# A change to a kernel

A Trainium2 kernel in raw Bass. Each change is traced through the code before it is run; then its result is given, and at the end why.

## The inputs

From the reference program:

~~~python
D_MODEL = 1024
BATCH = 1
SEQ = 256
DEPTH = 2
CHUNK = 64
Q_BLOCK = 128
EPS = 1e-6
N_MOD = 6
MLA_HEADS = 8
MLA_NOPE = 64
MLA_ROPE = 32
MLA_V = 64
Q_LORA = 256
KV_LORA = 128
ROPE_BASE = 10000.0
SB_HEADS = 8
SB_HEAD_DIM = 64
MLA_WIDTH = MLA_HEADS * MLA_V
SB_WIDTH = SB_HEADS * SB_HEAD_DIM
MIX_WIDTH = MLA_WIDTH + SB_WIDTH
IN_COLS = Q_LORA + KV_LORA + MLA_ROPE + 3 * SB_WIDTH
SPLIT_POINTS = (Q_LORA, Q_LORA + KV_LORA, Q_LORA + KV_LORA + MLA_ROPE,
                Q_LORA + KV_LORA + MLA_ROPE + SB_WIDTH,
                Q_LORA + KV_LORA + MLA_ROPE + 2 * SB_WIDTH)
D_FF = 2560
N_EXPERTS = 8
TOP_K = 2
D_FF_EXPERT = 3584
N_DENSE = (DEPTH + 1) // 2
N_MOE = DEPTH // 2
kernel_name = 'hymba_mla_stickbreaking_moe_adaln_chunk_causal'
_drawn_inputs = setup_inputs
def setup_inputs(seed: int = 0) -> dict:
    key = jax.random.key(seed)
    ks = jax.random.split(key, 24)
    f32 = jnp.float32
    def nrm(k, shape, scale):
        return jax.random.normal(k, shape, f32) * scale
    def gain(k, shape):
        return 1.0 + 0.1 * jax.random.normal(k, shape, f32)
    offset = jax.random.randint(ks[2], (BATCH, 1), 0, 64) * CHUNK
    positions = (offset + jnp.arange(SEQ, dtype=jnp.int32)[None, :]).astype(jnp.int32)
    return {
        'x': nrm(ks[0], (BATCH, SEQ, D_MODEL), 1.0),
        'c': nrm(ks[1], (BATCH, D_MODEL), 1.0),
        'positions': positions,
        'w_ada': nrm(ks[3], (DEPTH, D_MODEL, N_MOD * D_MODEL), 0.5 * D_MODEL ** -0.5),
        'b_ada': nrm(ks[4], (DEPTH, N_MOD * D_MODEL), 0.02),
        'g_mix': gain(ks[5], (DEPTH, D_MODEL)),
        'g_ffn': gain(ks[6], (DEPTH, D_MODEL)),
        'w_in': nrm(ks[7], (DEPTH, D_MODEL, IN_COLS), D_MODEL ** -0.5),
        'g_q_lat': gain(ks[8], (DEPTH, Q_LORA)),
        'w_uq': nrm(ks[9], (DEPTH, Q_LORA, MLA_HEADS * (MLA_NOPE + MLA_ROPE)), Q_LORA ** -0.5),
        'g_kv_lat': gain(ks[10], (DEPTH, KV_LORA)),
        'w_ukv': nrm(ks[11], (DEPTH, KV_LORA, MLA_HEADS * (MLA_NOPE + MLA_V)), KV_LORA ** -0.5),
        'g_grp_mla': gain(ks[12], (DEPTH, MLA_WIDTH)),
        'g_grp_sb': gain(ks[13], (DEPTH, SB_WIDTH)),
        'w_out': nrm(ks[14], (DEPTH, MIX_WIDTH, D_MODEL), MIX_WIDTH ** -0.5),
        'w_ff_gate': nrm(ks[15], (N_DENSE, D_MODEL, D_FF), D_MODEL ** -0.5),
        'w_ff_up': nrm(ks[16], (N_DENSE, D_MODEL, D_FF), D_MODEL ** -0.5),
        'w_ff_down': nrm(ks[17], (N_DENSE, D_FF, D_MODEL), D_FF ** -0.5),
        'w_router': nrm(ks[18], (N_MOE, D_MODEL, N_EXPERTS), D_MODEL ** -0.5),
        'b_router': nrm(ks[19], (N_MOE, N_EXPERTS), 0.01),
        'w_ex_gate': nrm(ks[20], (N_MOE, N_EXPERTS, D_MODEL, D_FF_EXPERT), D_MODEL ** -0.5),
        'w_ex_up': nrm(ks[21], (N_MOE, N_EXPERTS, D_MODEL, D_FF_EXPERT), D_MODEL ** -0.5),
        'w_ex_down': nrm(ks[22], (N_MOE, N_EXPERTS, D_FF_EXPERT, D_MODEL), D_FF_EXPERT ** -0.5),
        'g_final': gain(ks[23], (D_MODEL,)),
    }
def setup_inputs(seed=0):
    import zlib
    import numpy as np
    out = dict(_drawn_inputs(seed))
    spreads = {}
    factors = {'g_q_lat': 3.918, 'b_router': 7.861}
    for name, (base, spread) in spreads.items():
        noise = np.random.default_rng([zlib.crc32(name.encode()), seed]).standard_normal(out[name].shape)
        drawn = base * np.exp(spread * noise) if base else spread * noise
        out[name] = __import__('jax').numpy.asarray(drawn.astype(out[name].dtype))
    for name, factor in factors.items():
        out[name] = (out[name] * factor).astype(out[name].dtype)
    return out
~~~

## The kernel

This version passes the check below. Parts that the changes do not touch are left out, as marked.

~~~python
import math
from contextlib import ExitStack
from itertools import islice
import numpy as np
import concourse.bass as bass
from concourse import mybir
ALU = mybir.AluOpType
ACT = mybir.ActivationFunctionType
AX = mybir.AxisListType
F32 = mybir.dt.float32
F32R = mybir.dt.float32r
I32 = mybir.dt.int32
U32 = mybir.dt.uint32
P = 128
# ... lines 15 to 21 left out
HALF = 64
# ... lines 23 to 29 left out
def trunk_kernel(nc, x_in, c_in, positions, w_ada, b_ada, g_mix, g_ffn, w_in, g_q_lat, w_uq, g_kv_lat,
                 w_ukv, g_grp_mla, g_grp_sb, w_out, w_ff_gate, w_ff_up, w_ff_down, w_router, b_router,
                 w_ex_gate, w_ex_up, w_ex_down, g_final, out):
    L, D, _ = w_ada.shape
    T = x_in.shape[1]
    G = T // P
    KD = D // P
# ... lines 37 to 46 left out
    FC, EC = FF // 512, FE // 512
# ... lines 48 to 56 left out
        use = "pool" if (l, c) in POOL_SUMS else "dve"
# ... lines 58 to 171 left out
    TOGETHER = [tuple(range(c, min(c + 2, EC))) for c in range(0, EC, 2)]
# ... lines 173 to 176 left out
        for s, cs in enumerate(TOGETHER):
# ... lines 178 to 201 left out
    def by_row_pairs(v):
        return v.rearrange("p (a q k) -> p a k q", a=2, k=2)
    def in_blocks(v):
        return v.rearrange("p (a k q) -> p a k q", a=2, k=2)
    with ExitStack() as ctx:
        def sb(name, shape, dt=F32, where=None):
            return (where or ctx).enter_context(nc.sbuf_tensor(name, shape, dt))
        def sem(name):
            return ctx.enter_context(nc.semaphore(name))
        bank = [ctx.enter_context(nc.psum_tensor(f"bank{i}", [P, 512], F32)) for i in range(8)]
        lows = ExitStack()
        raw_low = sb("raw_low", [P, RAW, UNIT], F32R, where=lows)
        lows.close()
        raw = sb("raw", [P, RAW, UNIT])
        w_hi = sb("w_hi", [P, SPLIT, UNIT], F32R)
        landing = ExitStack()
        w_raw = sb("w_raw", [P, SPLIT, UNIT], where=landing)
        landing.close()
        w_lo = sb("w_lo", [P, SPLIT, UNIT], F32R)
        unused = ExitStack()
        pool_sum = sb("pool_sum", [P, 8, 512], where=unused)
        unused.close()
        fifth_hi = sb("fifth_hi", [P, UNIT], F32R)
        fifth_in = ExitStack()
        fifth_raw = sb("fifth_raw", [P, UNIT], where=fifth_in)
        fifth_in.close()
        fifth_lo = sb("fifth_lo", [P, UNIT], F32R)
        x = sb("x", [P, G, D])
        y = sb("y", [P, G, D])
# ... lines 231 to 236 stand in the diff
        early = ExitStack()
        q_t = sb("q_t", [QW, H, T], where=early)
        k_t = sb("k_t", [QW, H, T], where=early)
        early.close()
        late = ExitStack()
        more_hi = sb("more_hi", [P, UNIT], F32R, where=late)
        more_in = ExitStack()
        more_raw = sb("more_raw", [P, UNIT], where=more_in)
        more_in.close()
        more_lo = sb("more_lo", [P, UNIT], F32R, where=late)
        late.close()
        h_hi = sb("h_hi", [P, KD, T], F32R)
# ... lines 249 to 254 stand in the diff
        chunked = sb("chunked", [P, T])
        shift = sb("shift", [P, P], F32R)
        slot_no = sb("slot_no", [P, P])
        cols1 = sb("cols1", [P, P])
        cols2 = sb("cols2", [P, 32])
        mod = sb("mod", [P, L, 2, 2, KD])
        modt = sb("modt", [P, 2, KD])
# ... lines 262 to 265 left out
        summed = ExitStack()
        g_low = sb("g_low", [P, 2, 512], F32R, where=summed)
        u_low = sb("u_low", [P, 2, 512], F32R, where=summed)
        summed.close()
        ring_sum = sb("ring_sum", [P, 2, 512])
        final_gain = sb("final_gain", [P, D])
        wr = sb("wr", [P, KD, E])
# ... lines 273 to 304 left out
        hfn = sb("hfn", [P, KD, T], where=norm_only)
        norm_only.close()
        ff_sum = sb("ff_sum", [P, 6, 512], where=ffn)
        ffn.close()
        moe = ExitStack()
        general = ExitStack()
        acc = sb("acc", [P, G, D], where=general)
        general.close()
        second = ExitStack()
        second_ahead = sb("second_ahead", [P, UNIT], where=second)
        second.close()
        second_below = ExitStack()
        second_low = sb("second_low", [P, UNIT], F32R, where=second_below)
        second_below.close()
        routed = ExitStack()
        ys_hi = sb("ys_hi", [P, D], F32R, where=routed)
        ys_lo = sb("ys_lo", [P, D], F32R, where=routed)
        routed.close()
        hfm = sb("hfm", [P, KD, T], where=moe)
        e_act = sb("e_act", [P, 2, 512], where=moe)
# ... lines 325 to 331 stand in the diff
        first_ahead = sb("first_ahead", [P, UNIT], where=first)
        first.close()
        first_below = ExitStack()
        first_low = sb("first_low", [P, UNIT], F32R, where=first_below)
        first_below.close()
        scattered = ExitStack()
        gated_row = sb("gated_row", [P, 4, 512], where=scattered)
# ... lines 339 to 346 stand in the diff
        topf = sb("topf", [P, G, 8], where=moe)
        hot = sb("hot", [P, G, 2, E], where=moe)
        tw = sb("tw", [P, G, 4], where=moe)
        chosen = sb("chosen", [P, G, E], where=moe)
        comb = sb("comb", [P, G, E], where=moe)
        place = sb("place", [P, 2 * E + 1, COLS], where=moe)
        order_i = sb("order_i", [P, E], I32, where=moe)
        now = sb("now", [P, 4], where=moe)
        now_s = sb("now_s", [P, 4], where=moe)
        w_slot = sb("w_slot", [P, 2], where=moe)
        w_before = sb("w_before", [P, G], where=moe)
        full = sb("full", [P, 1], where=moe)
        full_i = sb("full_i", [P, 1], I32, where=moe)
        moe.close()
        pre = ExitStack()
# ... lines 362 to 387 left out
        cs_ready = sem("cs_ready"); w_done = sem("w_done"); stick_done = sem("stick_done"); pv_done = sem("pv_done")
# ... lines 389 to 399 left out
        place_done = sem("place_done"); order_ready = sem("order_ready"); shift_ready = sem("shift_ready")
        gate_kept = sem("gate_kept"); up_kept = sem("up_kept"); gate_added = sem("gate_added"); up_added = sem("up_added"); fsilu = sem("fsilu")
        fact_done = sem("fact_done"); f_tp = sem("f_tp"); fhi_done = sem("fhi_done"); flo_done = sem("flo_done")
# ... lines 403 to 405 left out
        hgs_ready = sem("hgs_ready"); hgs_high = sem("hgs_high"); hgs_done = sem("hgs_done")
# ... lines 407 to 437 left out
        def pair_in(n):
            if n in ahead_no:
                return ahead_in[ahead_no.index(n)], 16
            i, turn = place_of(n) % PAIR_RING, place_of(n) // PAIR_RING
# ... lines 442 to 447 stand in the diff
                return ff_sum[:, i, :]
            return pool_sum[:, i, :] if i < 8 else final_gain[:, (i - 8) * 512:(i - 7) * 512]
# ... lines 450 to 560 left out
        def _(pool):
# ... lines 562 to 604 left out
            for i in range(2):
                half = slice(i * RH, (i + 1) * RH)
# ... lines 607 to 609 left out
            pool.tensor_copy(shift[:, 0:HALF], ident[:, HALF:P]).then_inc(shift_ready, 1)
            pool.tensor_scalar(shift[:, HALF:P], ident[:, HALF:P], 0.0, None, ALU.mult).then_inc(shift_ready, 1)
            pool.wait_ge(cols_done, 1)
            for j, n in enumerate(units_of["pool"]):
# ... lines 614 to 616 left out
                for k in range(4):
# ... lines 618 to 620 left out
                    else:
                        done = 8 * i + 4 * half + k
                        pool.wait_ge(pool_sums, done)
                        pool.tensor_scalar(pool_sum[:, 5, :], w[:, k, :], ck, None, ALU.mult).then_inc(pool_terms, 1)
# ... lines 625 to 630 stand in the diff
            def link(ins):
                ins.then_inc(act_own, 1)
                own[0] += 1
                act_e.wait_ge(act_own, own[0])
            def hi(s):
# ... lines 636 to 640 left out
                act_e.activation(w_hi[:, s % SPLIT, 0:words], raw[:, n % RAW, 0:words], ACT.Copy).then_inc(hi_done, 1)
# ... lines 642 to 663 left out
            def evacuate(m, dst, gain, shift, ks=KD):
                for k in range(ks):
# ... lines 666 to 668 left out
                    if shift is None:
                        act_e.activation(dst[:, k, :], src, ACT.Copy, scale=gain(k)).then_inc(hf_done, 1)
                    else:
                        act_e.activation(dst[:, k, :], src, ACT.Identity, bias=shift(k), scale=gain(k)).then_inc(hf_done, 1)
            def hi_of(src, dst, landed, raw_at, used_at):
                act_e.wait_ge(landed, raw_at)
                act_e.wait_ge(split_used, used_at)
                act_e.activation(dst, src, ACT.Copy).then_inc(hi_done, 1)
# ... lines 677 to 682 left out
            act_e.activation(rows2[0:8, :], rows2[0:8, :], ACT.Silu).then_inc(c_silu, 1)
# ... lines 684 to 692 left out
            for l in range(L):
# ... lines 694 to 697 left out
                if l == 0:
# ... lines 699 to 704 left out
                    for j in range(2, 4):
                        act_e.activation(hf[:, 2 * j:2 * j + 2, :], bank[j][:, :].rearrange("p (k t) -> p k t", t=T),
                                         ACT.Copy).then_inc(late_rows, 1)
# ... lines 708 to 739 left out
                for g in range(G):
                    act_e.activation(lat[:, g, :], bank[g][:, 0:LAT], ACT.Copy).then_inc(lat_done, 1)
# ... lines 742 to 751 left out
                for g in range(G):
                    act_e.activation(v_sb[:, g, :], bank[2 + g][:, :], ACT.Copy).then_inc(vsb_done, 1)
# ... lines 754 to 756 left out
                for b in range(3):
                    col = 8 + 2 * l + b if b < 2 else 12 + l
                    src = bank[0][:, b * T:(b + 1) * T] if b < 2 else bank[1][:, 0:T]
                    act_e.activation(lat_t[:, b, :], src, ACT.Copy, scale=cols2[:, col:col + 1]).then_inc(latt_done, 1)
# ... lines 761 to 763 left out
                for g in range(G):
                    bq = 2 if g == 0 else 0
                    act_e.activation(q_tok[:, g, 0:5, :], bank[bq][:, 0:5 * QW].rearrange("p (h c) -> p h c", c=QW),
                                     ACT.Copy, scale=float(QW) ** -0.5).then_inc(qtok_done, 1)
                    act_e.activation(q_tok[:, g, 5:8, :], bank[bq + 1][:, 0:3 * QW].rearrange("p (h c) -> p h c", c=QW),
                                     ACT.Copy, scale=float(QW) ** -0.5).then_inc(qtok_done, 1)
# ... lines 770 to 774 left out
                for i in range(2):
                    kv = bank[2 + i][:, :].rearrange("p (h c) -> p h c", c=P)
                    act_e.activation(k_tok[:, 0, 4 * i:4 * i + 4, 0:HD], kv[:, :, 0:HD], ACT.Copy).then_inc(kv_act, 1)
                    act_e.activation(v_mla[:, 0, i * 256:(i + 1) * 256].rearrange("p (h c) -> p h c", c=HD),
                                     kv[:, :, HD:P], ACT.Copy).then_inc(kv_act, 1)
# ... lines 780 to 783 left out
                for i in range(0, 8, 2):
                    act_e.wait_ge(qk_tp, 8 * l + i + 1)
                    dst = (q_t if i < 4 else k_t)[:, 2 * (i % 4):2 * (i % 4) + 2, :]
                    act_e.activation(dst, bank[(4 + i) % 8][0:QW, :].rearrange("p (h t) -> p h t", t=T),
                                     ACT.Copy).then_inc(qt_act, 1)
                hi(s); s += 1
                for i in range(6 + 2):
                    if i < 6:
# ... lines 792 to 794 left out
                        if i >= 4:
                            act_e.wait_ge(cs_ready, t - 1)
# ... lines 797 to 849 left out
                if l == 0:
                    for j, (kind, c, half) in enumerate(ff_order):
                        if j >= FF_FIRST:
                            hi(s); s += 1
                        if (kind, half) == ("up", 1):
# ... lines 855 to 857 left out
                            for i in range(2):
                                act_e.activation(act[:, 2 * i:2 * i + 2, :], bank[i][:, :].rearrange("p (k t) -> p k t", t=T),
                                                 ACT.Silu).then_inc(silu_done, 1)
            def modulated_rows(of):
                for j in of:
# ... lines 863 to 865 left out
                    act_e.activation(y[:, g, half * 512:(half + 1) * 512], bank[i][:, :], ACT.Copy).then_inc(ym_done, 1)
# ... lines 867 to 874 left out
            def wide_rows(n):
                used((n, "L", "down", FINAL, 1))
                for i in range(2):
                    act_e.activation(ye_hi[:, i * 512:(i + 1) * 512], bank[4 + i][:, :], ACT.Copy,
                                     scale=w_slot[:, 0:1]).then_inc(yel_done, 1)
            def narrow_rows(n):
                used((n, "S", "down", FINAL, 1))
                for i in range(2):
                    act_e.activation(ys_hi[:, i * 512:(i + 1) * 512], bank[6 + i][:, :], ACT.Copy,
                                     scale=w_slot[:, 1:2]).then_inc(yes_done, 1)
            def evacuate_l(n, half):
                act_e.wait_ge(hgl_ready, n * 2 + (half + 1))
                act_e.activation(hg_hi[:, 4 * half:4 * half + 4, :],
                                 bank[1 if n > 0 else 6 + half][:, :].rearrange("p (k t) -> p k t", t=P),
                                 ACT.Copy).then_inc(hgl_high, 1)
            def evacuate_s(n):
# ... lines 891 to 896 stand in the diff
                act_e.activation(w_slot[:, i:i + 1], bank[6 + i][:, T:T + 1], ACT.Copy).then_inc(done, 1)
# ... lines 898 to 905 stand in the diff
                    act_e.wait_ge(f_tp, p * len(TOGETHER) + s)
                    act_e.activation(in_blocks(e_act[:, a, :]), by_row_pairs(bank[a][:, :]), ACT.Silu).then_inc(esilu, 1)
                def high_l(s, a):
                    act_e.wait_ge(e_tp, p * EC + (TOGETHER[s][a] + 1))
                    act_e.activation(e_hi[:, 4 * a:4 * a + 4, :],
                                     bank[turned_l(p, s, a)][:, :].rearrange("p (k t) -> p k t", t=P),
                                     ACT.Copy).then_inc(ehi_done, 1)
                def keep_gate(s, a):
                    used((p, "S", "gate", s, 2 * len(TOGETHER[s]) - 1))
                    act_e.activation(g_low[:, a, :], bank[a][:, :], ACT.Copy).then_inc(gate_kept, 1)
                def keep_up(q, s, a):
                    used((q, "S", "up", s, 2 * len(TOGETHER[s]) - 1))
# ... lines 918 to 924 stand in the diff
                        pair_hi_of(number[u])
                    mine, m = q == p, len(TOGETHER[s])
# ... lines 927 to 985 left out
            for i in range(2):
                act_e.wait_ge(row_gated, i + 1)
                act_e.activation(ye_hi[:, i * 512:(i + 1) * 512], e_act[:, i, :], ACT.Copy).then_inc(yel_done, 1)
            act_e.wait_ge(place_done, 1)
            more = act_e.value_load(full_i[0:1, 0:1])
            for i in range(2):
                act_e.wait_ge(row_gated, 2 + i + 1)
                act_e.activation(ys_hi[:, i * 512:(i + 1) * 512], e_act[:, i, :], ACT.Copy).then_inc(yes_done, 1)
            def rest_rows():
                for i in range(2):
                    act_e.activation(ye_hi[:, i * 512:(i + 1) * 512], bank[4 + i][:, :], ACT.Copy).then_inc(x_ye, 1)
            def rest_of_expert(q):
                def used(u):
                    act_e.wait_ge(split_used, q * NU + (S0 + E * NU + at[u] + 1))
                def high_t(c):
                    act_e.wait_ge(x_tp, q * EC + (c + 1))
                    act_e.activation(e_hi[:, 0:4, :], bank[2][:, :].rearrange("p (k t) -> p k t", t=P),
                                     ACT.Copy).then_inc(x_ehi, 1)
                for j, u in enumerate(order):
# ... lines 1005 to 1008 left out
                    if u == ("gate", 0, 0):
                        for i in range(2):
                            act_e.wait_ge(x_hg_ready, q * 2 + (i + 1))
                            act_e.activation(hg_hi[:, 4 * i:4 * i + 4, :],
                                             bank[6 + i][:, :].rearrange("p (k t) -> p k t", t=P), ACT.Copy).then_inc(x_high, 1)
# ... lines 1014 to 1016 left out
                    if u == ("gate", 1, 0):
                        act_e.wait_ge(x_sw_tp, q + 1)
                        act_e.activation(sel_t[:, :], bank[3][:, 0:T], ACT.Copy).then_inc(x_sw, 1)
                    if (kind, half) == ("up", 1):
# ... lines 1021 to 1023 left out
                        act_e.activation(in_blocks(e_act[:, 0, :]), by_row_pairs(bank[0][:, :]), ACT.Silu).then_inc(x_silu, 1)
# ... lines 1025 to 1048 left out
        def _(dve):
# ... lines 1050 to 1054 left out
            def lo(s):
# ... lines 1056 to 1058 left out
                dve.tensor_tensor(w_lo[:, s % SPLIT, 0:words], raw[:, n % RAW, 0:words],
                                  w_hi[:, s % SPLIT, 0:words].bitcast(F32), ALU.subtract).then_inc(lo_done, 1)
# ... lines 1061 to 1069 left out
            def split_operand(m, src, parts=range(4)):
                for j in parts:
                    if j == 0:
                        for k in range(2):
# ... lines 1074 to 1076 left out
                            dve.tensor_tensor(h_lo[:, k, :], src[:, k, :], h_hi[:, k, :].bitcast(F32),
                                              ALU.subtract).then_inc(h_done, 1)
# ... lines 1079 to 1083 left out
                    dve.tensor_tensor(h_lo[:, part, :], src[:, part, :], h_hi[:, part, :].bitcast(F32),
                                      ALU.subtract).then_inc(h_done, 1)
# ... lines 1086 to 1110 left out
            def mod_shift(l, i, b, c0):
                p0 = l * 48 + 24 * i
                dve.tensor_tensor(mod[:, l, i, 0, :], bank[b][:, c0:c0 + KD], cols1[:, p0:p0 + KD], ALU.add).then_inc(mod_done, 1)
            def mod_gain(l, i, b, c0):
# ... lines 1115 to 1117 left out
                dve.scalar_tensor_tensor(out=mod[:, l, i, 1, :], in0=modt[:, i, :], scalar=1.0,
                                         in1=cols1[:, gcol:gcol + KD], op0=ALU.add, op1=ALU.mult).then_inc(mod_done, 1)
# ... lines 1120 to 1175 left out
            for l in range(L):
# ... lines 1177 to 1266 left out
                for i in range(6 + 2):
# ... lines 1268 to 1274 left out
                    if i >= 2:
                        j = i - 2
                        t = 6 * l + j
                        dve.wait_ge(cs_ready, t + 1)
                        dve.tensor_tensor(zm[:, j % 3, :], zm[:, j % 3, :], bank[1][:, :],
                                          ALU.subtract).then_inc(w_done, 1)
# ... lines 1281 to 1370 left out
                if l == 0:
# ... lines 1372 to 1376 left out
                    def gated_ff(c):
# ... lines 1378 to 1386 left out
                        dve.tensor_tensor(a_lo[:, c % 2, :, :], act[:, :, :], a_hi[:, c % 2, :, :].bitcast(F32),
                                          ALU.subtract).then_inc(a_done, 1)
# ... lines 1389 to 1403 left out
            def lo_of(src, hi, lo, hi_at):
                dve.wait_ge(hi_done, hi_at)
                dve.tensor_tensor(lo, src, hi.bitcast(F32), ALU.subtract).then_inc(lo_done, 1)
# ... lines 1407 to 1427 left out
            dve.tensor_tensor(tw[:, :, 0], top[:, :, 1], top[:, :, 0], ALU.subtract).then_inc(rd_done, 1)
# ... lines 1429 to 1460 left out
            def split_l(n, half):
                dve.wait_ge(hgl_high, n * 2 + (half + 1))
                part = slice(4 * half, 4 * half + 4)
                dve.tensor_tensor(hg_lo[:, part, :], bank[1 if n > 0 else 6 + half][:, :].rearrange("p (k t) -> p k t", t=P),
                                  hg_hi[:, part, :].bitcast(F32), ALU.subtract).then_inc(hgl_done, 1)
            def select(slot, done):
                for g in range(G):
                    dve.tensor_scalar(sel[:, g, :], slot_no[:, :], slot[:, g:g + 1], None, ALU.is_equal).then_inc(done, 1)
# ... lines 1469 to 1512 left out
            for i, cap in enumerate((P, HALF)):
# ... lines 1514 to 1518 left out
            link(dve.scalar_tensor_tensor(out=full[:, :], in0=place[:, E - 1, 5:6], scalar=float(P // HALF), in1=full[:, :],
                                          op0=ALU.mult, op1=ALU.max))
            dve.tensor_copy(full_i[:, :], full[:, :]).then_inc(place_done, 1)
            def wide_low_rows(n):
                for i in range(2):
                    c = slice(i * 512, (i + 1) * 512)
                    dve.wait_ge(yel_done, n * 2 + (i + 1))
                    dve.scalar_tensor_tensor(out=ye_lo[:, c], in0=bank[4 + i][:, :], scalar=w_slot[:, 0:1],
                                             in1=ye_hi[:, c].bitcast(F32), op0=ALU.mult, op1=ALU.subtract).then_inc(yll_done, 1)
            def narrow_low_rows(n):
                for i in range(2):
                    c = slice(i * 512, (i + 1) * 512)
                    dve.wait_ge(yes_done, n * 2 + (i + 1))
# ... lines 1532 to 1538 stand in the diff
                g, half = i // 2, i % 2
                cs = slice(half * 512, (half + 1) * 512)
                dve.wait_ge(sc_ready, n * 4 + 4)
                dve.tensor_tensor(gated_row[:, i, :], bank[4 + i][:, :], gate_f[:, cs], ALU.mult).then_inc(acc_done, 1)
            def sum_row(n, i):
                g, half = i // 2, i % 2
                cs = slice(half * 512, (half + 1) * 512)
                dve.wait_ge(acc_done, n * 4 + i + 1)
                dve.tensor_tensor(x[:, g, cs], x[:, g, cs], gated_row[:, i, :], ALU.add).then_inc(row_added, 1)
# ... lines 1548 to 1561 stand in the diff
                    dve.wait_ge(esilu, p * EC + (TOGETHER[s][a] + 1))
                    dve.wait_ge(split_used, S0 + number[p, "L", "up", s, 2 * m - 1] + 1)
                    dve.tensor_tensor(in_blocks(e_act[:, a, :]), in_blocks(e_act[:, a, :]),
                                      by_row_pairs(bank[2 + a if s < FINAL else 3][:, :]), ALU.mult).then_inc(ea_done, 1)
                def low_l(s, a):
                    dve.wait_ge(ehi_done, p * EC + (TOGETHER[s][a] + 1))
                    dve.tensor_tensor(e_lo[:, 4 * a:4 * a + 4, :],
                                      bank[turned_l(p, s, a)][:, :].rearrange("p (k t) -> p k t", t=P),
                                      e_hi[:, 4 * a:4 * a + 4, :].bitcast(F32), ALU.subtract).then_inc(elo_done, 1)
                for u in body[p]:
# ... lines 1572 to 1574 left out
                    mine, m = q == p, len(TOGETHER[s])
# ... lines 1576 to 1649 left out
            def low_of_gated(dst, hi, copied, done, halves=range(2)):
                for i in halves:
                    c = slice(i * 512, (i + 1) * 512)
                    dve.wait_ge(copied, 2 * (PAIRS - 1) + i + 1)
                    dve.tensor_tensor(dst[:, c], e_act[:, i, :], hi[:, c].bitcast(F32), ALU.subtract).then_inc(done, 1)
            dve.wait_ge(f_tp, PAIRS * len(TOGETHER))
# ... lines 1656 to 1673 left out
            def rest_low_rows(n):
                for i in range(2):
                    c = slice(i * 512, (i + 1) * 512)
                    dve.wait_ge(x_ye, n * 2 + (i + 1))
                    dve.tensor_tensor(ye_lo[:, c], bank[4 + i][:, :], ye_hi[:, c].bitcast(F32),
                                      ALU.subtract).then_inc(x_yl, 1)
# ... lines 1680 to 1686 left out
            def rest_of_expert(q):
                def used(u):
                    dve.wait_ge(split_used, q * NU + (S0 + E * NU + at[u] + 1))
                def gated(c):
                    dve.wait_ge(x_silu, q * EC + (c + 1))
                    used(("up", c, 1))
                    dve.tensor_tensor(in_blocks(e_act[:, 0, :]), in_blocks(e_act[:, 0, :]), by_row_pairs(bank[1][:, :]), ALU.mult).then_inc(x_ea, 1)
                def low_t(c):
                    dve.wait_ge(x_ehi, q * EC + (c + 1))
                    dve.tensor_tensor(e_lo[:, 0:4, :], bank[2][:, :].rearrange("p (k t) -> p k t", t=P),
                                      e_hi[:, 0:4, :].bitcast(F32), ALU.subtract).then_inc(x_elo, 1)
                for j, u in enumerate(order):
                    kind, c, half = u
                    lo_of(raw[:, (N0 + j) % RAW, :], w_hi[:, j % SPLIT, :], w_lo[:, j % SPLIT, :], q * NU + (S0 + E * NU + j + 1))
                    if u == ("gate", 0, 0):
                        for i in range(2):
                            dve.wait_ge(x_high, q * 2 + (i + 1))
                            part = slice(4 * i, 4 * i + 4)
                            dve.tensor_tensor(hg_lo[:, part, :], bank[6 + i][:, :].rearrange("p (k t) -> p k t", t=P),
                                              hg_hi[:, part, :].bitcast(F32), ALU.subtract).then_inc(x_hg, 1)
# ... lines 1707 to 1735 left out
            with dve.Else():
                dve.wait_ge(fin_x, 4)
                dve.tensor_scalar(acc[:, :, :], x[:, :, :], 0.0, None, ALU.mult).then_inc(x_zero, 1)
                dve.tensor_scalar(sel_t[:, :], strict[:, :], 0.0, None, ALU.mult).then_inc(x_sw, 1)
# ... lines 1740 to 1752 left out
        def _(pe):
# ... lines 1754 to 1824 left out
            def rows_product(banks, cols, m=None, by_group=False):
                for half in range(2):
                    wh, wl = split_unit()
# ... lines 1828 to 1837 left out
            def rows_half(banks, cols, half, m=None):
                wh, wl = split_unit()
# ... lines 1840 to 1847 left out
            def columns_half(b0, half, m=None, between=None):
                wh, wl = split_unit()
# ... lines 1850 to 1861 left out
            def columns_by_parts(b0, half, m):
                wh, wl = split_unit_high()
# ... lines 1864 to 1887 left out
            pe.transpose(bank[0][:, 0:8], rows2[0:8, :], ident[0:8, 0:8]).then_inc(cols_tp, 1)
            pe.wait_ge(small_in, 16 * 7)
            pe.transpose(bank[1][:, 0:P], rows1[:, :], ident[:, :])
            pe.transpose(bank[1][:, P:P + 30], rows2[0:30, :], ident[0:30, 0:30]).then_inc(cols_tp, 1)
# ... lines 1892 to 1895 left out
            for l in range(L):
# ... lines 1897 to 1979 left out
                for i in range(6 + 3):
# ... lines 1981 to 1998 left out
                    if 1 <= i <= 6:
# ... lines 2000 to 2011 left out
                        last.then_inc(cs_ready, 1)
# ... lines 2013 to 2065 left out
                def group_product(b, half, operand=None, by_group=False):
                    wh, wl = split_unit()
# ... lines 2068 to 2092 left out
                if l == 0:
                    for c in range(FC + 1):
# ... lines 2095 to 2101 left out
                        if c > 0:
# ... lines 2103 to 2108 left out
                            for pair in range(2):
                                wh, wl = split_unit()
# ... lines 2111 to 2123 left out
            for k in range(KD):
                if k < KD - 2:
                    pe.wait_ge(hf_done, KD * (L * ONE_LAYER - 1) + k + 1)
                else:
                    pe.wait_ge(hfm_last, k - (KD - 2) + 1)
# ... lines 2129 to 2184 left out
            def pair(p):
# ... lines 2186 to 2193 left out
                def tiles(s, i):
                    m = len(TOGETHER[s])
                    per = 4 // m
                    return [(k, i * per + k, a) for k in range(per) for a in range(m)]
                def into_l(kind, s, i, banks):
                    wh, wl = unit((p, "L", kind, s, i))
                    for k, kk, a in tiles(s, i):
                        cs = slice(a * 512, (a + 1) * 512)
                        mm(bank[banks[a]][:, :], hg_hi[:, kk, :], wh[:, k, cs], start=kk == 0, stop=False, skip_group_check=True)
                        mm(bank[banks[a]][:, :], hg_lo[:, kk, :], wh[:, k, cs], start=False, stop=False, skip_group_check=True)
                    low_parts((p, "L", kind, s, i))
                    for k, kk, a in tiles(s, i):
                        cs = slice(a * 512, (a + 1) * 512)
                        last = mm(bank[banks[a]][:, :], hg_hi[:, kk, :], wl[:, k, cs], start=False, stop=kk == 7,
                                  skip_group_check=True)
                    last.then_inc(split_used, 1)
                def into_s(kind, s, i, banks):
# ... lines 2211 to 2222 stand in the diff
                        b = turned_l(p, s, a)
                        pe.wait_ge(ea_done, p * EC + (c + 1))
                        for t in range(4):
                            last = pe.transpose(bank[b][:, t * P:(t + 1) * P], e_act[:, a, t * P:(t + 1) * P], ident[:, :])
                        last.then_inc(e_tp, 1)
# ... lines 2228 to 2248 stand in the diff
                    c, pair_of = TOGETHER[s][i // 2], i % 2
                    tiles_of = [(half, k, 2 * pair_of + k) for half in range(2) for k in range(2)]
                    for half, k, kk in tiles_of:
                        cs = slice(half * 512, (half + 1) * 512)
                        mm(bank[4 + half][:, :], e_hi[:, 4 * (i // 2) + kk, :], wh[:, k, cs], start=c == 0 and kk == 0,
                           stop=False, skip_group_check=True)
                        mm(bank[4 + half][:, :], e_lo[:, 4 * (i // 2) + kk, :], wh[:, k, cs], start=False, stop=False,
                           skip_group_check=True)
                    low_parts((p, "L", "down", s, i))
                    for half, k, kk in tiles_of:
                        cs = slice(half * 512, (half + 1) * 512)
                        last = mm(bank[4 + half][:, :], e_hi[:, 4 * (i // 2) + kk, :], wl[:, k, cs], start=False,
                                  stop=c == LAST and kk == 3, skip_group_check=True)
                    last.then_inc(split_used, 1)
                def down_s(q, s, i):
                    wh, wl = unit((q, "S", "down", s, i))
                    c, pair_of = TOGETHER[s][i // 2], i % 2
# ... lines 2266 to 2288 left out
                S4 = len(TOGETHER)
                for s, chunks_of in enumerate(TOGETHER):
# ... lines 2291 to 2294 left out
                    if before_s > 0:
                        pe.wait_ge(fsilu, before_s)
# ... lines 2297 to 2304 left out
                        if i == (0 if s > 0 else 1) and before_s > 0:
                            turn_s(*old)
                    if s < FINAL and before_s > 0:
# ... lines 2308 to 2313 stand in the diff
                        pe.wait_ge(flo_done, p * S4 + s)
                        if s == 1:
                            pe.wait_ge(tl_done, p * 2 + 2)
                            pe.wait_ge(ts_done, p * 2 + 2)
                        for i in range(2 * len(TOGETHER[old[1]])):
                            down_s(*old, i)
                            if (s, i) == (FINAL, 1) and p + 1 < PAIRS:
                                gather_l(p + 1, 0)
                    pe.wait_ge(esilu, p * EC + (chunks_of[-1] + 1))
                    if s > 0:
# ... lines 2324 to 2329 stand in the diff
                            turn_l(0)
                        if (s, i) == (FINAL, 1) and p + 1 < PAIRS:
                            pe.wait_ge(hgl_done, p * 2 + 3)
# ... lines 2333 to 2350 left out
                    for i in range(n):
# ... lines 2352 to 2358 left out
                        if (s, i) == (0, 2):
                            if p > 0:
                                pe.wait_ge(acc_done, p * 4)
                            selection(6, sel, now, tl_ready)
                            selection(7, sel_s, now_s, ts_ready)
                if p == PAIRS - 1:
                    turn_s(p, FINAL)
                    pe.wait_ge(flo_done, PAIRS * S4)
                    for i in range(2):
                        down_s(p, FINAL, i)
            pe.wait_ge(ym_done, 2)
# ... lines 2370 to 2376 stand in the diff
            for i in range(4):
                ts, cs = slice(i // 2 * P, (i // 2 + 1) * P), slice(i % 2 * 512, (i % 2 + 1) * 512)
                mm(bank[i][:, :], sel_t[:, ts], ye_hi[:, cs], start=True, stop=False, skip_group_check=True)
                mm(bank[i][:, :], sel_t[:, ts], ye_lo[:, cs], start=False, stop=False, skip_group_check=True)
            for half in range(2):
                cs = slice(half * 512, (half + 1) * 512)
                pe.wait_ge(yls_done, 2 * (PAIRS - 1) + half + 1)
                for g in range(G):
                    ts = slice(g * P, (g + 1) * P)
# ... lines 2386 to 2388 left out
            def rest_gather(n):
                pe.wait_ge(x_sel, n * 2 + 2)
                for k in range(KD):
                    for g in range(G):
                        last = mm(bank[6 + k // 4][:, (k % 4) * P:(k % 4 + 1) * P], y[:, g, k * P:(k + 1) * P], sel[:, g, :],
# ... lines 2394 to 2407 left out
            def rest_of_expert(q):
# ... lines 2409 to 2415 left out
                def into(kind, c, b):
                    for half in range(2):
                        wh, wl = unit((kind, c, half))
# ... lines 2419 to 2432 left out
                def down(c, pair_of):
                    pe.wait_ge(x_elo, q * EC + (c + 1))
                    wh, wl = unit(("down", c, pair_of))
# ... lines 2436 to 2488 left out
~~~

## The check

Each version is built for the chip and then run in the instruction-level simulator with its race detector on. The run must end, and the outputs must be finite and agree with the reference within bounds. A version can fail by a data race, a semaphore race, a deadlock, NaN or inf, wrong values, a read of memory that it has not written, or a refusal by the build. The simulator fills memory that was never written with NaN and refuses most reads of bytes that still belong to an earlier tile.

## Change 1, to the kernel above

~~~diff
--- before.py
+++ after.py
@@ -231,6 +231,8 @@
         mixed = ExitStack()
         sel_s = sb("sel_s", [P, G, P], where=mixed)
         sel_ts = sb("sel_ts", [P, T], F32R, where=mixed)
+        sel = sb("sel", [P, G, P], where=mixed)
+        sel_t = sb("sel_t", [P, T], F32R, where=mixed)
         mixed.close()
         gate_m = sb("gate_m", [P, D])
         gate_f = sb("gate_f", [P, D])
@@ -249,6 +251,9 @@
         h_lo = sb("h_lo", [P, KD, T], F32R)
         ident = sb("ident", [P, P])
         ones = sb("ones", [P, P])
+        later = ExitStack()
+        shift_up = sb("shift_up", [P, P], F32R, where=later)
+        later.close()
         from_here = sb("from_here", [P, P])
         before = sb("before", [P, P])
         strict = sb("strict", [P, T])
@@ -325,7 +330,7 @@
         e_hi = sb("e_hi", [P, 8, P], F32R, where=moe)
         e_lo = sb("e_lo", [P, 8, P], F32R, where=moe)
         f_pack = sb("f_pack", [P, 8, P], F32R, where=moe)
-        gs_pack = sb("gs_pack", [P, KD, P], F32R, where=moe)
+        gs_pack = sb("gs_pack", [P, KD, 3 * HALF], F32R, where=moe)
         hg_hi = sb("hg_hi", [P, KD, P], F32R, where=moe)
         hg_lo = sb("hg_lo", [P, KD, P], F32R, where=moe)
         first = ExitStack()
@@ -339,8 +344,6 @@
         scattered.close()
         ye_hi = sb("ye_hi", [P, D], F32R, where=moe)
         ye_lo = sb("ye_lo", [P, D], F32R, where=moe)
-        sel = sb("sel", [P, G, P], where=moe)
-        sel_t = sb("sel_t", [P, T], F32R, where=moe)
         logits = sb("logits", [P, G, E], where=moe)
         top = sb("top", [P, G, 8], where=moe)
         topi = sb("topi", [P, G, 8], U32, where=moe)
@@ -442,6 +445,12 @@
             return ring_in[i], 16 * (turn + 1 + ((N0 + i) // RAW if i < RAW else 0))
         RAW_TURNS = sum(place_of(n) % PAIR_RING == 0 for n in unit_at.values())
         assert all(sum(r % PAIR_RING == i for r in unit_at) == RAW_TURNS for i in range(RAW))
+        def half_of(a):
+            return slice(a * HALF, (a + 1) * HALF)
+        def by_chunk(v, m):
+            return v.rearrange("p (a k) t -> p a k t", a=m)
+        def turned_s(m):
+            return bank[2][:, 0:4 * m * HALF].rearrange("p (k a t) -> p a k t", a=m, t=HALF)
         def sum_in_ff(r):
             i = r - IN_FF.start
             if i < 6:
@@ -625,6 +634,9 @@
                         pool.wait_ge(pool_terms, done - i)
                         ins = pool.tensor_tensor(pool_sum[:, i, :], pool_sum[:, i, :], pool_sum[:, 5, :], ALU.add)
                     ins.then_inc(pool_sums, 1)
+            pool.wait_ge(cs_ready, 6 * L)
+            pool.tensor_copy(shift_up[:, HALF:P], ident[:, 0:HALF]).then_inc(shift_ready, 1)
+            pool.tensor_scalar(shift_up[:, 0:HALF], ident[:, 0:HALF], 0.0, None, ALU.mult).then_inc(shift_ready, 1)
         @block.scalar
         def _(act_e):
             own = [0]
@@ -891,6 +903,8 @@
                 act_e.wait_ge(hgs_ready, n + 1)
                 act_e.activation(gs_pack[:, :, 0:HALF], bank[3 if n > 0 else 5][:, :].rearrange("p (k t) -> p k t", t=HALF),
                                  ACT.Copy).then_inc(hgs_high, 1)
+                act_e.wait_ge(hgs_high, 2 * n + 1)
+                act_e.activation(gs_pack[:, :, P:P + HALF], gs_pack[:, :, 0:HALF].bitcast(F32), ACT.Copy).then_inc(hgs_high, 1)
             def keep_selection(i, n, ready, dst, done):
                 act_e.wait_ge(ready, n + 1)
                 act_e.activation(dst[:, :], bank[6 + i][:, 0:T], ACT.Copy).then_inc(done, 1)
@@ -898,8 +912,7 @@
             def high_s(p, s):
                 m = len(TOGETHER[s])
                 act_e.wait_ge(f_tp, p * len(TOGETHER) + s + 1)
-                act_e.activation(f_pack[:, 0:4 * m, 0:HALF], bank[2][:, 0:4 * m * HALF].rearrange("p (k t) -> p k t", t=HALF),
-                                 ACT.Copy).then_inc(fhi_done, 1)
+                act_e.activation(by_chunk(f_pack[:, 0:4 * m, 0:HALF], m), turned_s(m), ACT.Copy).then_inc(fhi_done, 1)
             def pair(p):
                 def silu_l(s, a):
                     used((p, "L", "gate", s, 2 * len(TOGETHER[s]) - 1))
@@ -918,7 +931,8 @@
                     act_e.activation(u_low[:, a, :], bank[2 + a][:, :], ACT.Copy).then_inc(up_kept, 1)
                 def silu_s(q, s, a):
                     act_e.wait_ge(gate_added, q * EC + (TOGETHER[s][a] + 1))
-                    act_e.activation(in_blocks(e_act[:, a, :]), by_row_pairs(bank[a][:, :]), ACT.Silu).then_inc(fsilu, 1)
+                    act_e.activation(in_blocks(e_act[half_of(a), 0, :]), by_row_pairs(bank[a][half_of(a), :]),
+                                     ACT.Silu).then_inc(fsilu, 1)
                 for u in body[p]:
                     q, who, kind, s, i = u
                     if number[u] >= 4:
@@ -1532,7 +1546,7 @@
                     dve.scalar_tensor_tensor(out=ys_lo[:, c], in0=bank[6 + i][:, :], scalar=w_slot[:, 1:2],
                                              in1=ys_hi[:, c].bitcast(F32), op0=ALU.mult, op1=ALU.subtract).then_inc(yls_done, 1)
             def split_s(n):
-                dve.wait_ge(hgs_high, n + 1)
+                dve.wait_ge(hgs_high, 2 * n + 1)
                 dve.tensor_tensor(gs_pack[:, :, HALF:P], bank[3 if n > 0 else 5][:, :].rearrange("p (k t) -> p k t", t=HALF),
                                   gs_pack[:, :, 0:HALF].bitcast(F32), ALU.subtract).then_inc(hgs_done, 1)
             def gate_row(n, i):
@@ -1548,14 +1562,14 @@
             def low_s(p, s):
                 m = len(TOGETHER[s])
                 dve.wait_ge(fhi_done, p * len(TOGETHER) + s + 1)
-                dve.tensor_tensor(f_pack[:, 0:4 * m, HALF:P], bank[2][:, 0:4 * m * HALF].rearrange("p (k t) -> p k t", t=HALF),
-                                  f_pack[:, 0:4 * m, 0:HALF].bitcast(F32), ALU.subtract).then_inc(flo_done, 1)
+                dve.tensor_tensor(by_chunk(f_pack[:, 0:4 * m, HALF:P], m), turned_s(m),
+                                  by_chunk(f_pack[:, 0:4 * m, 0:HALF], m).bitcast(F32), ALU.subtract).then_inc(flo_done, 1)
             def gated_s(p, s):
                 for a, c in enumerate(TOGETHER[s]):
                     dve.wait_ge(fsilu, p * EC + (c + 1))
                     dve.wait_ge(up_added, p * EC + (c + 1))
-                    dve.tensor_tensor(in_blocks(e_act[:, a, :]), in_blocks(e_act[:, a, :]), by_row_pairs(bank[2 + a][:, :]),
-                                      ALU.mult).then_inc(fact_done, 1)
+                    rows = in_blocks(e_act[half_of(a), 0, :])
+                    dve.tensor_tensor(rows, rows, by_row_pairs(bank[2 + a][half_of(a), :]), ALU.mult).then_inc(fact_done, 1)
             def pair(p):
                 def gated_l(s, a):
                     m = len(TOGETHER[s])
@@ -2211,12 +2225,13 @@
                     wh, wl = unit((p, "S", kind, s, i))
                     for k, kk, a in tiles(s, i):
                         cs = slice(a * 512, (a + 1) * 512)
-                        mm(bank[banks[a]][:, :], gs_pack[:, kk, :], wh[:, k, cs], start=kk == 0, stop=False, skip_group_check=True)
+                        mm(bank[banks[a]][:, :], gs_pack[:, kk, a * HALF:a * HALF + P], wh[:, k, cs], start=kk == 0, stop=False,
+                           skip_group_check=True)
                     low_parts((p, "S", kind, s, i))
                     for k, kk, a in tiles(s, i):
                         cs = slice(a * 512, (a + 1) * 512)
-                        last = mm(bank[banks[a]][:, :], gs_pack[:, kk, :], wl[:, k, cs], start=False, stop=kk == 7,
-                                  skip_group_check=True)
+                        last = mm(bank[banks[a]][:, :], gs_pack[:, kk, a * HALF:a * HALF + P], wl[:, k, cs], start=False,
+                                  stop=kk == 7, skip_group_check=True)
                     last.then_inc(split_used, 1)
                 def turn_l(s):
                     for a, c in enumerate(TOGETHER[s]):
@@ -2228,21 +2243,19 @@
                 def add_gate(s):
                     for a, c in enumerate(TOGETHER[s]):
                         pe.wait_ge(gate_kept, p * EC + (c + 1))
-                        mm(bank[a][:, :], shift[:, :], g_low[:, a, :], start=False, stop=True,
+                        mm(bank[a][:, :], (shift, shift_up)[a][:, :], g_low[:, a, :], start=False, stop=True,
                            skip_group_check=True).then_inc(gate_added, 1)
                 def add_up(s):
                     for a, c in enumerate(TOGETHER[s]):
                         pe.wait_ge(up_kept, p * EC + (c + 1))
-                        mm(bank[2 + a][:, :], shift[:, :], u_low[:, a, :], start=False, stop=True,
+                        mm(bank[2 + a][:, :], (shift, shift_up)[a][:, :], u_low[:, a, :], start=False, stop=True,
                            skip_group_check=True).then_inc(up_added, 1)
                 def turn_s(q, s):
                     for a, c in enumerate(TOGETHER[s]):
                         pe.wait_ge(fact_done, q * EC + (c + 1))
-                    for a, c in enumerate(TOGETHER[s]):
-                        for t in range(4):
-                            o = (4 * a + t) * HALF
-                            last = pe.transpose(bank[2][:, o:o + HALF], e_act[0:HALF, a, t * P:(t + 1) * P],
-                                                ident[0:HALF, 0:HALF])
+                    n = HALF * len(TOGETHER[s])
+                    for t in range(4):
+                        last = pe.transpose(bank[2][:, t * n:(t + 1) * n], e_act[0:n, 0, t * P:(t + 1) * P], ident[0:n, 0:n])
                     last.then_inc(f_tp, 1)
                 def down_l(s, i):
                     wh, wl = unit((p, "L", "down", s, i))
@@ -2308,6 +2321,7 @@
                         pe.wait_ge(flo_done, p * S4 + s)
                     if s == 0 and p > 0:
                         pe.wait_ge(hgs_done, p + 1)
+                        pe.wait_ge(hgs_high, 2 * (p + 1))
                     for i in range(n):
                         into_l("up", s, i, (2, 3) if s < FINAL else (3,))
                     if before_s > 0:
@@ -2324,6 +2338,7 @@
                         turn_l(s)
                     if (p, s) == (0, 0):
                         pe.wait_ge(hgs_done, 1)
+                        pe.wait_ge(hgs_high, 2)
                     for i in range(n):
                         into_s("gate", s, i, (0, 1))
                         if s == 0 and p > 0 and i == 1:
@@ -2370,7 +2385,7 @@
             gather_l(0, 0)
             pe.wait_ge(ym_done, 4)
             gather_l(0, 1)
-            pe.wait_ge(shift_ready, 2)
+            pe.wait_ge(shift_ready, 4)
             for p in range(PAIRS):
                 pair(p)
             pe.wait_ge(yll_done, 2 * PAIRS)
~~~

### Trace

1. Hunks in order.
   - `sel` and `sel_t` move from `moe` into `mixed`, over the bytes of `gate_m`.
   - `shift_up` [P,P] is added in `later`, over the bytes of `from_here`.
   - `gs_pack` widens from 128 to 192 columns.
   - Helpers `half_of`, `by_chunk` and `turned_s` (bank 2) are added.
   - Pool fills `shift_up` after `cs_ready` reaches 6*L; `shift_ready` then totals 4.
   - `evacuate_s` copies the high part to `gs_pack[:, :, 128:192]`; `hgs_high` counts two per pair.
   - `high_s` and `low_s` use the new views. `silu_s` and `gated_s` place chunk a in partition half a of `e_act[:, 0, :]`.
   - `split_s` waits for 2n+1. `into_s` slides its operand window by a*64. `add_gate` and `add_up` choose `shift` or `shift_up`.
   - `turn_s` makes four transposes of up to 128 rows. PE gains `hgs_high` waits and a `shift_ready` wait of 4.

2. Space. `sel_s` is 2*128*4 = 1024 bytes per partition, and `sel_ts`, `sel` and `sel_t` are 1024 each. Together they take 4096, which is exactly `gate_m` at D = 1024. `gs_pack` grows by 8*64*4 = 2048 bytes and `moe` loses 2048. `shift_up` takes 512 bytes over the 512 of `from_here`. There is no net growth.

3. Can `sel` overwrite a live `gate_m`? `gate_m` serves the mixing of each layer. The `select` writes come after routing, and routing needs the finished x. `sel_s` and `sel_ts` already share these bytes in the same phase. The exact last read of `gate_m` is left out; the printed lines show no conflict.

4. Can `shift_up` overwrite a live `from_here`? Pool waits for `cs_ready` >= 6*L = 12. PE issues `last.then_inc(cs_ready, 1)` for `1 <= i <= 6` in each of two layers, so 12 is the final increment of that product. The Trainium skill says matmuls start and complete in program order, so earlier PE reads have finished. The body at lines 2000 to 2011 is left out. PE waits for `shift_ready` 4 before `pair(0)`, covering all four Pool writes. The copy fills columns 64 to 127 and the multiply by zero fills columns 0 to 63, so every byte is written before use.

5. `hgs_high`, pair 0. ACT's copy of the high part raises it to 1. ACT waits for 1, then writes columns 128:192 and raises it to 2. DVE waits for 1 and writes 64:128. PE waits for `hgs_done` 1 and `hgs_high` 2. Pair 1 uses 3, 4, and PE's `2 * (p + 1)` = 4. All increments come from ACT's FIFO, so no value has two sources. Can the third block overwrite a window the previous pair still reads? It follows `hgs_ready` n+1 just as the first block does, and that comes from a PE gather. No new hazard appears.

6. `into_s` arithmetic. For a = 0 the window 0:128 is [hi, lo], so output rows 0 to 63 are the hi product and rows 64 to 127 the lo product. `shift[k, m] = ident[k, 64+m]` brings row 64+m to row m. For a = 1 the window 64:192 is [lo, hi], so hi lands in rows 64 to 127. `shift_up[k, 64+m] = ident[k, m]` adds row m onto row 64+m. The final sums sit in `half_of(a)`, where `silu_s` and `gated_s` read them. Inputs and outputs start in the same quadrant. This part is right.

7. `e_act` reuse. S now puts chunk a = 1 into slot 0 instead of slot 1. Can the next `silu_l` into slot 0 arrive before `turn_s` has read it? For s = 1, PE runs `turn_s(*old)` after gate unit i = 0, while `silu_l` waits for the last gate unit, i = 3. At s = 0 of a later pair the turn is at i = 1, still before 3. At the final step m = 1, two units run and the turn is at i = 0 before i = 1. The transposes precede the increment that releases the overwrite.

8. `turn_s`, m = 2: n = 128. For t = 0 to 3, `bank[2][:, t * n:(t + 1) * n]` receives the transpose of `e_act[0:128, 0, t*128:...]`. The first 64 columns of each block are chunk 0 and the next 64 are chunk 1. In units of 64 columns, bank 2 holds (t0,a0), (t0,a1), (t1,a0), (t1,a1), up to (t3,a1). The identity is 128 by 128, and 512 fp32 columns fit one bank.

9. Do the views in `high_s` undo that interleave? The destination is `by_chunk(f_pack[:, 0:8, 0:HALF], 2)`, `"p (a k) t -> p a k t"`, of shape [128, 2, 4, 64]. The source is `turned_s(2)`, read here as of shape [128, 4, 2, 64]. The axes are not exchanged, on that reading.
   - On that reading the source walks bank 2 in plain memory order: block 0, 1, 2, up to 7.
   - The destination also walks `f_pack` blocks 0, 1, 2, up to 7 in order.
   - Both have 512 elements per partition, so the element counts match.
   - Paired element by element, `f_pack[1]` receives (t0,a1), `f_pack[2]` receives (t1,a0), and `f_pack[4]` receives (t2,a0).

10. What should `f_pack` hold? Its old order was o = (4a + t)*64, chunk first, and `by_chunk` restates it. Thus block 1 should be (t1,a0) and block 4 should be (t0,a1). The L side shows the same convention, `e_hi[:, 4 * (i // 2) + kk, :]`. The operand index in `down_s` lies in left-out lines 2266 on, but the diff changes none of them, and the old producer fixed the order they expect. Under the new copy only blocks 0 and 7 are right, so six of eight tiles meet the wrong rows of the down weights.

11. `low_s` subtracts `by_chunk(f_pack hi)` from `turned_s(m)`, paired in the same element order. High and low therefore agree with each other but sit in the same wrong places, and nothing repairs the order. For the single-chunk last step m = 1 element order gives the right tiles. The fault concerns the three two-chunk steps of every pair.

12. Does the shape difference stop the build? Every printed elementwise line gives its operands equal shapes, and a shape check in the builder would refuse unequal ones at once. The Trainium skill does not say that such a check exists. It describes each operand as its own start address and step/count pairs, and requires the written count to match, which it does here. What the printed lines establish is the wrong pairing.

13. Weighing. Semaphores, aliasing and the sliding operand hold where printed. The certain fault is `turned_s` keeping k before a. All values are finite, so the narrow experts' down product mixes chunks with the wrong weights, and the error enters x through the scattered rows. The forecast is finite wrong values, with refusal over unequal shapes as the alternative.

Verdict before the run: it gives wrong values (chance of passing: 4 in 100).

### Result

The version passed the check. It also gave the right result on a Trainium2 chip.

## Why change 1 passed

A near version failed with a data race:

~~~text
PsumBankConflict: PSUM bank conflict (core 0): DVE READ(bank5) and the earlier Activation READ(bank5) both use PSUM bank 5, partitions 0-31, and nothing orders them: the earlier instruction is Activation instruction #327 and engine DVE is only synchronized with Activation instructions through #326.
Prior Instruction I-2374 : ACT Activation out=[dt.float32r@gs_pack_set+128:[[1536, 128], [192, 8], [1, 64]]] in=[dt.float32@bank5_set:[[512, 128], [1, 512]], 0, 1, 0] func=ActivationFunctionType.Copy  update:S[hgs_high]++1
[cut]
~~~

From that version to this one:

~~~diff
--- before.py
+++ after.py
@@ -902,8 +902,8 @@
             def evacuate_s(n):
                 act_e.wait_ge(hgs_ready, n + 1)
-                for c in (0, 2 * HALF):
-                    act_e.activation(gs_pack[:, :, c:c + HALF],
-                                     bank[3 if n > 0 else 5][:, :].rearrange("p (k t) -> p k t", t=HALF),
-                                     ACT.Copy).then_inc(hgs_high, 1)
+                act_e.activation(gs_pack[:, :, 0:HALF], bank[3 if n > 0 else 5][:, :].rearrange("p (k t) -> p k t", t=HALF),
+                                 ACT.Copy).then_inc(hgs_high, 1)
+                act_e.wait_ge(hgs_high, 2 * n + 1)
+                act_e.activation(gs_pack[:, :, P:P + HALF], gs_pack[:, :, 0:HALF].bitcast(F32), ACT.Copy).then_inc(hgs_high, 1)
             def keep_selection(i, n, ready, dst, done):
                 act_e.wait_ge(ready, n + 1)
~~~

The place most easily broken is the third block of `gs_pack`. In `evacuate_s` ACT reads the gather's bank, `bank[3 if n > 0 else 5]`, and raises `hgs_high` to 2n+1. `split_s` waits for just that value, so DVE then reads the same bank. The second ACT copy, which does not wait for that DVE read, must therefore stay off it. It does: its source is `gs_pack[:, :, 0:HALF].bitcast(F32)`, in SBUF, and `act_e.wait_ge(hgs_high, 2 * n + 1)` makes it wait for ACT's own first copy. PE's `hgs_high` waits (2, then `2 * (p + 1)`) cover the new block.

The near version made both copies from PSUM in a loop. The message names ACT #327, writing `gs_pack_set+128`, against a DVE read of bank 5, with DVE synchronized only through #326, the first copy. That is pair 0, n = 0.

The deciding rule is that ACT and DVE may not touch one bank and quadrant at once, even when both only read. The message applies it, and the Trainium skill's PSUM page measures read against read raising `PSUM_COLLISION`. The near version on the chip: not run.

The trace in hindsight. Step 9 went wrong in its reading of `turned_s` and so in its conclusion. "The axes are not exchanged" is a misreading of the printed strings: `turned_s` is `"p (k a t) -> p a k t"`, with a before k, and from the misreading six of eight `f_pack` tiles were said to be misplaced. The run and the chip gave the right result, so that misplacement, and what steps 10, 11 and 13 conclude from it, is refuted. So is step 12's closing sentence, "What the printed lines establish is the wrong pairing". The passing version does not have the fault. Step 9 itself derived unequal shapes, [128, 2, 4, 64] against [128, 4, 2, 64], and assumed a flat pairing of them. Step 12 noted that every other printed elementwise line has equal operand shapes. That should have kept the trace from calling a fault certain. The printed `by_chunk` and `turned_s` strings in fact give equal shapes, [128, 2, 4, 64] for m = 2, and they show how the two views are paired: `f_pack` block 4a + k receives the bank 2 block of transpose k and chunk a, which is the chunk-first order.

Step 5 counted `hgs_high` correctly but closed with "No new hazard appears" without asking which memory the second ACT copy reads while `split_s` reads the bank. The printed source operand in `evacuate_s` and the 2n+1 wait in `split_s` answer that.

To carry over. When a second evacuation copy is added beside another engine's read of the same PSUM bank, check which memory it reads and which copy's increment releases the other engine, since two reads also collide. When two derived views of one copy seem to have different shapes, recheck both views before forecasting a permutation fault.
